# A change to a kernel

A Trainium2 kernel in Tile. Each change is traced through the code before it is run; then its result is given, and at the end why.

## The inputs

From the reference program:

~~~python
D_MODEL = 1024
BATCH = 1
SEQ = 256
DEPTH = 2
CHUNK = 64
Q_BLOCK = 128
P_DIM = 256
MLA_HEADS = 8
MLA_NOPE = 64
MLA_ROPE = 32
MLA_V = 64
Q_LORA = 256
KV_LORA = 256
ROPE_BASE = 10000.0
SB_HEADS = 8
SB_DIM = 64
FOX_HEADS = 16
FOX_DIM = 64
D_FF = ((-(-8 * D_MODEL // 3)) + 255) // 256 * 256
DEEPNORM_ALPHA = (2.0 * DEPTH) ** 0.25
DEEPNORM_BETA = (8.0 * DEPTH) ** -0.25
N_EVEN = (DEPTH + 1) // 2
N_ODD = DEPTH // 2
IN_A = Q_LORA + KV_LORA + MLA_ROPE
IN_B = 3 * SB_HEADS * SB_DIM
IN_C = 3 * FOX_HEADS * FOX_DIM + FOX_HEADS
MIX_A = MLA_HEADS * MLA_V + SB_HEADS * SB_DIM
MIX_C = FOX_HEADS * FOX_DIM
DEPTH_2 = 1
D_MIX = D_MODEL
RET_HEADS = 4
RET_DK = 128
RET_DV = 128
RET_CHUNK = 128
NSA_HEADS = 8
NSA_KV_GROUPS = 2
NSA_HPG = NSA_HEADS // NSA_KV_GROUPS
NSA_DH = 64
CMP_LEN = 32
CMP_STRIDE = 16
CMP_HID = 256
SEL_BLOCK = 64
SEL_TOPN = 16
WINDOW = 512
FORCED_SCORE = 1e9
ROPE_THETA = 10000.0
PEER_HEADS = 8
PEER_NKEYS = 128
PEER_TOPK = 16
PEER_DQ = 256
def setup_inputs(seed=0):
    out = dict(first_inputs(seed))
    for name, value in second_inputs(seed + 1).items():
        if name != "x":
            out[name + "_2"] = value
    return out
def setup_inputs(seed=0):
    import zlib
    import numpy as np
    out = dict(_drawn_inputs(seed))
    spreads = {}
    factors = {'a_q_norm': 8.0,
     'a_kv_norm': 8.0,
     'ple_b_gate': 8.0,
     'b_ada_2': 3.448,
     'g_norm_mix_2': 8.0,
     'pe_cmp_k_2': 8.0,
     'pe_cmp_v_2': 8.0,
     'w_cmp_k1_2': 3.569,
     'b_cmp_k1_2': 8.0,
     'w_cmp_k2_2': 3.546,
     'b_cmp_v1_2': 40.966,
     'g_norm_ffn_2': 7.647,
     'g_norm_final_2': 7.789}
    for name, (base, spread) in spreads.items():
        noise = np.random.default_rng([zlib.crc32(name.encode()), seed]).standard_normal(out[name].shape)
        drawn = base * np.exp(spread * noise) if base else spread * noise
        out[name] = __import__('jax').numpy.asarray(drawn.astype(out[name].dtype))
    for name, factor in factors.items():
        out[name] = (out[name] * factor).astype(out[name].dtype)
    return out
~~~

## The kernel

This version passes the check below. Parts that the changes do not touch are left out, as marked.

~~~python
import math
from contextlib import ExitStack
import numpy as np
import concourse.bass as bass
import concourse.tile as tile
from concourse import mybir
F32 = mybir.dt.float32
F32R = mybir.dt.float32r
BF = mybir.dt.bfloat16
U32 = mybir.dt.uint32
AF = mybir.ActivationFunctionType
ALU = mybir.AluOpType
# ... lines 13 to 17 left out
D = 1024
DFF = 2816
NF = DFF // 128
# ... lines 21 to 47 left out
def constants():
# ... lines 49 to 89 left out
    ab = np.zeros((32, 4))
# ... lines 91 to 99 left out
    cb = np.zeros((128, 4, 128))
# ... lines 101 to 105 left out
def feat(w, per):
    K, N = w.shape
    kc, nf = K // 128, N // 128
# ... lines 109 to 111 left out
def tokm(w, kper):
    K, N = w.shape
    return np.ascontiguousarray(
        w.reshape(K // 128 // kper, kper, 128, N).transpose(0, 2, 1, 3).reshape(K // 128 // kper, 128, kper * N))
def swap_half(a, axis=-1):
    x, y = np.split(a, 2, axis=axis)
    return np.concatenate([y, x], axis=axis)
def prep(z):
# ... lines 120 to 123 left out
    o["x_tm"] = np.ascontiguousarray(x.reshape(2, 128, D).transpose(1, 0, 2).reshape(128, 2 * D))
    o["x_T"] = np.ascontiguousarray(x.T.reshape(8, 128, 256).transpose(1, 0, 2).reshape(128, 2048))
    o["p_T"] = np.ascontiguousarray(z["p"][:, 0].transpose(0, 2, 1).reshape(2, 2, 128, 256)
                                    .transpose(0, 2, 1, 3).reshape(2, 128, 512))
    w = z["a_w_in"][0]
    cq, ckv, kr, sb = np.split(w, [256, 512, 544], axis=1)
    sb = sb.reshape(D, 3, 512)
    v = sb[:, 2]
    o["a_g0"] = tokm(np.concatenate([ckv, kr, v[:, :64]], 1), 4)
    o["a_g1"] = tokm(np.concatenate([cq, v[:, 64:160]], 1), 4)
    o["a_g2"] = tokm(v[:, 160:], 4)
    qk = np.stack([sb[:, 0].reshape(D, 4, 128), sb[:, 1].reshape(D, 4, 128)], 2).reshape(D, 1024)
    o["a_sb"] = feat(qk, 2)
    uq = z["a_w_uq"][0].reshape(256, 8, 96)
# ... lines 138 to 144 stand in the diff
    o["c_g0"] = tokm(np.concatenate([fl, v[:, :336]], 1), 4)
    o["c_g1"] = tokm(v[:, 336:688], 4)
    o["c_g2"] = tokm(v[:, 688:], 4)
    qk = np.stack([qkv[:, 0].reshape(D, 8, 128), qkv[:, 1].reshape(D, 8, 128)], 2).reshape(D, 2048)
    o["c_qk"] = feat(qk, 2)
    o["c_out"] = np.concatenate([tokm(z["c_w_out"][0][:, :512], 4), tokm(z["c_w_out"][0][:, 512:], 4)], 0)
    for l in range(2):
        w13 = np.stack([z["ffn_w1"][l].reshape(D, NF, 128), z["ffn_w3"][l].reshape(D, NF, 128)], 2).reshape(D, 2 * DFF)
        o[f"f13_{l}"] = feat(w13, 2)
        w2 = z["ffn_w2"][l]
        ch = np.zeros((2, 6, 128, 2048), np.float32)
        for h in range(2):
            k = 0
            for i, n in enumerate(W2C):
                ch[h, i, :, :n * 512] = tokm(w2[k * 128:(k + n) * 128, h * 512:(h + 1) * 512], n)[0]
                k += n
        o[f"f2_{l}"] = ch.reshape(12, 128, 2048)
        g = z["ple_w_gate"][l]
        o[f"pg_{l}"] = np.concatenate([tokm(g[:, :512], 4), tokm(g[:, 512:], 4)], 0)
        pp = z["ple_w_proj"][l]
        o[f"pp_{l}"] = tokm(pp, 2)
    o["ada"] = np.ascontiguousarray(z["w_ada_2"][0].reshape(4, 2, 128, 6, 1024).transpose(3, 0, 2, 1, 4).reshape(24, 128, 2048))
    w = z["w_in_2"][0]
    sp = np.split(w, np.cumsum([512, 512, 512, 512, 512, 128, 128, 128, 128, 128, 128]), axis=1)
# ... lines 169 to 175 stand in the diff
        o[f"cw2{n}"] = np.ascontiguousarray(z[f"w_cmp_{n}2_2"][0].reshape(2, 128, 64).transpose(1, 0, 2).reshape(128, 128))
    w = z["w_out_2"][0]
    nsa = w[512:].reshape(2, 4, 64, D).transpose(1, 0, 2, 3).reshape(512, D)
    w = np.concatenate([nsa, w[:512]], 0)
    o["m_out"] = np.concatenate([tokm(w[:, :512], 4), tokm(w[:, 512:], 4)], 0)
    o["pq"] = feat(z["w_peer_q_2"][0], 2)
    o["sk"] = np.ascontiguousarray(z["peer_subkeys_2"][0].reshape(16, 128, 128).transpose(2, 0, 1).reshape(128, 2048))
    dn = z["peer_down_2"][0].reshape(64, 2, 128, 8, 128).transpose(0, 4, 1, 3, 2)
    o["dn"] = np.ascontiguousarray(dn.reshape(64, 128, 2048))
    o["up"] = np.ascontiguousarray(z["peer_up_2"][0].reshape(64, 2, 128, 1024).transpose(0, 2, 1, 3).reshape(64, 128, 2048))
# ... lines 186 to 192 left out
        for nm in ("ln1", "ln2"):
# ... lines 194 to 206 left out
        for nm in ("ln1", "ln2"):
# ... lines 208 to 220 left out
def build(tc, nc, I, out, dbg=None):
    P = 128
    es = ExitStack()
    cp = es.enter_context(tc.tile_pool(name="cp", bufs=1))
    wp = es.enter_context(tc.tile_pool(name="wp", bufs=1))
    xp = es.enter_context(tc.tile_pool(name="xp", bufs=2))
    sp = es.enter_context(tc.tile_pool(name="sp", bufs=4))
    ps = es.enter_context(tc.tile_pool(name="ps", bufs=4, space=PSUM))
    dr = es.enter_context(tc.tile_pool(name="dr", bufs=1, space=DRAM))
    cnt = [0]
    def nm(s):
        cnt[0] += 1
        return f"{s}_{cnt[0]}"
    def acc():
        return ps.tile([P, 512], F32, tag="acc", name=nm("acc"))
    def mt():
        return ps.tile([P, 512], F32, tag="mt", name=nm("mt"))
# ... lines 238 to 241 left out
    def C(k, rows=P):
        c, o, w = CON[k]
        return cons[c][:rows, o:o + w]
    vec = cp.tile([P, NVEC], F32, name="vec")
    def V(k):
        o, w = VEC[k]
        return vec[:, o:o + w]
    epsln = cp.tile([P, 1], F32, name="epsln")
    eps6 = cp.tile([P, 1], F32, name="eps6")
# ... lines 251 to 254 left out
    def raw(src, n):
        r = wp.tile([P, 2048], F32, tag="wr", name=nm("wr"), bufs=4)
        nc.sync.dma_start(r[:, :n], src)
        return r
# ... lines 259 to 262 left out
            hi = wp.tile([P, 1024], F32R, tag="wh", name=nm("wh"), bufs=4)
# ... lines 264 to 269 left out
    def row(k, n=D):
        r = xp.tile([P, D], F32, tag="row", name=nm("row"), bufs=2)
# ... lines 272 to 274 left out
    def queued(inst):
        if pe_last[0] is not None:
            tc.add_manual_dep(inst.ins, pe_last[0].ins.name,
                              mybir.DependencyInfo(mybir.DependencyClass.NoSync, mybir.DependencyReason.DATA),
                              reason="order")
        pe_last[0] = inst
    def mm(o, l, r, start, stop):
        queued(nc.tensor.matmul(o, l, r, start=start, stop=stop))
    def tr(o, i):
        queued(nc.tensor.transpose(o, i, C("ident")))
    def mm3(o, lh, ll, rh, rl, first, last):
        mm(o, lh, rh, start=first, stop=False)
        mm(o, lh, rl, start=False, stop=False)
        mm(o, ll, rh, start=False, stop=last)
    def put_hl(h, l, src):
        nc.scalar.copy(h, src)
        nc.vector.tensor_sub(l, src, h.bitcast(F32))
    def dump(key, x):
        if dbg is not None and key in dbg:
            nc.sync.dma_start(dbg[key], x.rearrange("p a b -> p (a b)"))
    tp = es.enter_context(tc.tile_pool(name="tp", bufs=1))
    Z = {}
    def T_tiles(js, pool=None):
        pool = pool or tp
        return {j: (pool.tile([P, 2, 256], F32R, tag=f"xh{j}", name=nm("xh")),
                    pool.tile([P, 2, 256], F32R, tag=f"xl{j}", name=nm("xl"))) for j in js}
    def tsl(tt):
        return slice(tt * 128, (tt + 1) * 128)
    def csl(half):
        return slice(half * 512, (half + 1) * 512)
    def TX(T):
        def f(k, tt):
# ... lines 307 to 318 stand in the diff
                        mm3(banks[tt][:, :n], xh, xl, h[:, s], l[:, s], k == 0, k == K - 1)
# ... lines 320 to 327 stand in the diff
            for k in range(8):
                xh, xl = T[k // 2]
                mm3(b[:, a * 256:(a + 1) * 256], h[:, tsl(k)], l[:, tsl(k)], xh[:, k % 2], xl[:, k % 2], k == 0, k == 7)
        return b
    def rstd_of(var, eps, scale, shape):
        r = sp.tile(shape, F32, tag="rstd", name=nm("rstd"))
        nc.scalar.activation(r, var, AF.Sqrt, bias=eps, scale=scale)
        nc.vector.reciprocal(r, r)
        return r
    def transposed(src, g=None, b=None):
        T = T_tiles(range(4))
        for j in range(4):
            m = mt().rearrange("p (k t) -> p k t", k=2)
# ... lines 341 to 351 left out
    def layer_norm(r, key):
        grow, brow = row(key[:3] + "g" + key[3]), row(key[:3] + "b" + key[3])
        st = sp.tile([P, 2, 2, 6], F32, tag="st", name=nm("st"), bufs=2)
        mv = sp.tile([P, 2, 2], F32, tag="mv", name=nm("mv"))
        for tt in range(2):
            for hh in range(2):
                nc.vector.bn_stats(st[:, tt, hh], r[:, tt, csl(hh)])
            nc.vector.bn_aggr(mv[:, tt], st[:, tt])
        rs = rstd_of(mv[:, :, 1], epsln, 1.0, [P, 2])
        for tt in range(2):
            nc.vector.tensor_scalar(r[:, tt], r[:, tt], mv[:, tt, 0:1], rs[:, tt:tt + 1],
                                    op0=ALU.subtract, op1=ALU.mult)
        T = transposed(r, V(key[:3] + "g" + key[3]), V(key[:3] + "b" + key[3]))
        for tt in range(2):
# ... lines 366 to 375 stand in the diff
        def cb(tt, half, b):
            nc.vector.scalar_tensor_tensor(r[:, tt, csl(half)], x[:, tt, csl(half)], ROOT2, b, op0=ALU.mult, op1=ALU.add)
        return cb
    def logits(q, k, extra, mask):
        banks = []
        for j in range(2):
            b = mt()
            for qs, n in ((0, 128), (128, 256)):
                o = b[:, qs:qs + n]
                mm(o, q(j)[:, qs:qs + 128], k(j)[:, :n], start=True, stop=False)
                if extra is not None:
                    el, er = extra(j)
                    mm(o, el[:, qs:qs + 128], er[:, :n], start=False, stop=False)
                mm(o[:, n - 128:n], identb, mask, start=False, stop=True)
            banks.append(b)
        return banks
    def PT_tile():
        return Z["ap"].tile([P, 384], F32, tag="PT", name=nm("PT"), bufs=4)
    def transposeP(pt):
        outs = []
        for j in range(2):
            m = mt()
            for b in range(3):
                tr(m[:, tsl(b)], pt[:, j, tsl(b)])
            t = PT_tile()
            if j == 0:
                nc.scalar.copy(t, m[:, :384])
            else:
                nc.vector.tensor_copy(t, m[:, :384])
            outs.append(t)
        return outs
    def softmax_pair(q, k, scale, mask, extra=None, gate=None):
        banks = logits(q, k, extra, mask)
        pt = Z["ap"].tile([P, 2, 384], F32, tag="P", name=nm("P"), bufs=2)
        sm = sp.tile([P, 2, 2], F32, tag="sm", name=nm("sm"))
        for j in range(2):
            mx = sp.tile([P, 2], F32, tag="mx", name=nm("mx"))
            nc.vector.reduce_max(mx[:, 0:1], banks[j][:, 0:128], axis=AX.X)
            nc.vector.reduce_max(mx[:, 1:2], banks[j][:, 128:384], axis=AX.X)
            nc.vector.tensor_scalar(mx, mx, -scale, None, op0=ALU.mult)
            for c, s in ((0, slice(0, 128)), (1, slice(128, 384))):
                nc.scalar.activation(pt[:, j, s], banks[j][:, s], AF.Exp, bias=mx[:, c:c + 1], scale=scale,
                                     accum_out=sm[:, c, j:j + 1])
        nc.vector.reciprocal(sm, sm)
        if gate is not None:
            nc.vector.tensor_mul(sm, sm, gate)
# ... lines 422 to 428 stand in the diff
            mm(r[:, 0:256], v(0, j), PT[j][:, 0:256], start=start, stop=False)
            mm(r[:, 128:256], v(1, j), PT[j][:, 256:384], start=False, stop=stop)
# ... lines 431 to 436 stand in the diff
        return m
    ada = {}
    def ada_chunk(i, pool):
        g, k2 = divmod(i, 4)
        r = raw(I["ada"][i], 2048)
        if k2 == 0:
            ada["a"] = pool.tile([P, D], F32, tag="ada", name=nm("ada"))
        a = ada["a"]
        for kk in range(2):
            k = 2 * k2 + kk
            w = r[:, kk * D:(kk + 1) * D]
            if k == 0:
                nc.vector.tensor_scalar(a, w, sc[:, 0:1], None, op0=ALU.mult)
            else:
                nc.vector.scalar_tensor_tensor(a, w, sc[:, k:k + 1], a, op0=ALU.mult, op1=ALU.add)
        if k2 == 3:
            br = row("bga1" if g == 2 else "bga2") if g in (2, 5) else None
# ... lines 454 to 464 left out
    def ple_proj(l, pool):
        pr = pool.tile([P, 2, D], F32, tag="pr", name=nm("pr"))
        pt = pool.tile([P, 512], F32, tag="pT", name=nm("pT"))
# ... lines 468 to 472 left out
        for half in range(2):
# ... lines 474 to 479 left out
    def ffn_ple(x, l, ada_ids):
        with tc.tile_pool(name=f"ff{l}", bufs=1) as fp:
# ... lines 482 to 484 left out
            T = layer_norm(x, f"ln1{l}")
# ... lines 486 to 496 left out
            cb = residual(x, r)
            def Tg(k, tt):
                return gh[:, k, tsl(tt)], gl[:, k, tsl(tt)]
            for half in range(2):
                token_major(Tg, [I[f"f2_{l}"][half * 6 + i, :, :W2C[i] * 512] for i in range(6)], W2C, 512,
                            lambda tt, b, half=half: cb(tt, half, b), K=NF)
            br = row(f"pleb{l}")
            T = layer_norm(r, f"ln2{l}")
# ... lines 505 to 516 left out
    T = T_tiles(range(4))
# ... lines 518 to 521 left out
    identb = bmask(cp, "ident")
# ... lines 523 to 525 left out
    with tc.tile_pool(name="a0", bufs=1) as hp:
        load_con(hp, "con0")
        nc.sync.dma_start(x.rearrange("p a b -> p (a b)"), I["x_tm"])
        kT = hp.tile([P, 8, 256], F32, name="kT")
        qT = hp.tile([P, 8, 256], F32, name="qT")
        va = hp.tile([P, 2, 512], F32, name="va")
        vsb = hp.tile([P, 2, 512], F32, name="vsb")
        oT = T_tiles(range(4), hp)
        negones = hp.tile([P, P], F32, name="negones")
        nc.gpsimd.memset(negones, -1.0)
        mchunk, mpast = bmask(hp, "chunk"), bmask(hp, "pastT")
        with tc.tile_pool(name="a0p", bufs=1) as pp0:
            kr = pp0.tile([P, 2, 128], F32, name="kr")
            nc.gpsimd.memset(kr, 0.0)
            xn_kv, xn_q = [None] * 2, [None] * 2
            def rms_half(b):
# ... lines 542 to 544 left out
                rs = rstd_of(ss, eps6, 1.0 / 256, [P, 1])
# ... lines 546 to 562 left out
            def cb2(tt, b):
                nc.scalar.copy(vsb[:, tt, 160:512], b[:, :352])
            def small_T(xn, g, tag):
                m = mt().rearrange("p (k t) -> p k t", k=2)
                for tt in range(2):
                    for kk in range(2):
                        tr(m[:, kk, tsl(tt)], xn[tt][:, tsl(kk)])
                t = sp.tile([P, 2, 256], F32, tag="tT", name=nm("tT"), bufs=2)
                h = pp0.tile([P, 2, 256], F32R, tag=tag + "h", name=nm("cTh"))
                l = pp0.tile([P, 2, 256], F32R, tag=tag + "l", name=nm("cTl"))
                for kk in range(2):
                    nc.vector.tensor_scalar(t[:, kk], m[:, kk], g[:, kk:kk + 1], None, op0=ALU.mult)
                put_hl(h, l, t)
                return h, l
            def head_feat(w, cT, done):
                for hq in range(4):
                    b = acc()
                    h, l = w[hq // 2]
                    for a in range(2):
                        for k in range(2):
                            s = tsl((2 * (hq % 2) + a) * 2 + k)
                            mm3(b[:, a * 256:(a + 1) * 256], h[:, s], l[:, s], cT[0][:, k], cT[1][:, k], k == 0, k == 1)
                    done(hq, b.rearrange("p (a t) -> p a t", a=2))
            group8(T, "a_g0", 352, cb0)
            group8(T, "a_g1", 352, cb1)
            kvT = small_T(xn_kv, V("kvn"), "kv")
            mkr = mt()
            for tt in range(2):
                tr(mkr[:, tsl(tt)], kr[:, tt])
            for a in range(8):
                if a % 2:
# ... lines 594 to 599 stand in the diff
                b = acc()
                for wi in range(2):
                    h = w[wi][0].rearrange("p (a k n) -> p a k n", a=4, k=2)
                    l = w[wi][1].rearrange("p (a k n) -> p a k n", a=4, k=2)
                    o = b[:, wi * 256:(wi + 1) * 256].rearrange("p (a n) -> p a n", a=4)
                    for k in range(2):
# ... lines 606 to 661 stand in the diff
        load_con(hp, "con1")
        mcaus = bmask(hp, "causal")
        oT = T_tiles(range(4), hp)
        vf = hp.tile([P, 2, D], F32, name="vf")
        lf = hp.tile([P, 2, 32], F32, name="lf")
        bfr = row("misc")
        ap = hp
        Z["ap"] = hp
        def cbf0(tt, b):
            t = sp.tile([P, 3, 16], F32, tag="lft", name=nm("lft"))
            nc.vector.tensor_add(t[:, 0], b[:, 0:16], bfr[:, 0:16])
            nc.scalar.activation(t[:, 1], t[:, 0], AF.Abs)
            nc.scalar.activation(t[:, 1], t[:, 1], AF.Exp, scale=-1.0)
            nc.scalar.activation(t[:, 1], t[:, 1], AF.Ln, bias=1.0)
            for d in range(2):
# ... lines 677 to 683 stand in the diff
        ab = C("foxab", 32)
        dk = hp.tile([32, 256], F32, name="dk")
# ... lines 686 to 698 stand in the diff
            nc.vector.tensor_copy(qk[:, 1], b[:, 256:])
# ... lines 700 to 712 stand in the diff
        sq = sp.tile([P, D], BF, tag="sqd", name=nm("sqd"), bufs=1)
        ss = sp.tile([P, 2], F32, tag="ss2", name=nm("ss2"))
        for tt in range(2):
            nc.scalar.activation(sq, x[:, tt], AF.Square, accum_out=ss[:, tt:tt + 1])
        rs = rstd_of(ss, eps6, 1.0 / D, [P, 2])
        xn = new_x()
        for tt in range(2):
            nc.vector.tensor_scalar(xn[:, tt], x[:, tt], rs[:, tt:tt + 1], None, op0=ALU.mult)
        return transposed(xn, am[:, i], modT[:, 2 * i])
    def ctab(k, tt):
        return C(k).rearrange("p (t d) -> p t d", t=2)[:, tt]
    with tc.tile_pool(name="a2", bufs=1) as hp:
        Z["ap"] = hp
        load_con(hp, "conM")
        mcaus = bmask(hp, "causal2")
        for i, g in ((0, "gmix"), (1, "gffn")):
            nc.vector.scalar_tensor_tensor(am[:, i], modT[:, 2 * i + 1], 1.0, V(g), op0=ALU.add, op1=ALU.mult)
        T = rms_T(x, 0)
# ... lines 731 to 740 left out
        ksw = hp.tile([P, 2, 2, 128], F32, name="ksw")
        vsw = hp.tile([P, 2, 2, 128], F32, name="vsw")
        gate = hp.tile([P, 2, 24], F32, name="gate")
        nqr = hp.tile([P, 2, 512], F32, tag="m4b", name="nqr")
        sg = hp.tile([P, 2, 512], F32, name="sg")
        rqk = [hp.tile([P, 2, 512], F32, tag=f"rqk{i}", name=f"rqk{i}") for i in range(2)]
        rv = hp.tile([P, 2, 512], F32, name="rv")
        def cbm0(tt, b):
# ... lines 749 to 752 left out
        def cbm1(tt, b):
            for d in range(2):
                nc.scalar.copy(kvc[:, 1, tt, :, d], b[:, 0:128].rearrange("p (g d) -> p g d", g=2))
            nc.scalar.copy(vsw[:, tt].rearrange("p a n -> p (a n)"), b[:, 128:384])
            nc.scalar.activation(gate[:, tt], b[:, 384:408], AF.Sigmoid)
        def cbm2(tt, b):
            A, Bt = rope_tm(b, 8, 64, ctab("nsac", tt), ctab("nsas", tt))
            nc.gpsimd.tensor_add(nqr[:, tt].rearrange("p (h d) -> p h d", h=8), A, Bt)
        def cbm3(tt, b):
            nc.scalar.activation(sg[:, tt], b, AF.Silu)
        def cbrope(dst):
            def f(tt, b):
                A, Bt = rope_tm(b, 4, 128, ctab("retc", tt), ctab("rets", tt))
                nc.gpsimd.tensor_add(dst[:, tt].rearrange("p (h d) -> p h d", h=4), A, Bt)
# ... lines 767 to 775 stand in the diff
                tr(m[:, tsl(i)], s)
            nc.scalar.copy(dst, m[:, :len(srcs) * 128])
        mrow = row("misc")
        kcb = hp.tile([P, 4, 128], F32, name="kcb")
        vcb = hp.tile([P, 4, 128], F32, name="vcb")
# ... lines 781 to 787 stand in the diff
                for tt in range(2):
                    tr(m[:, g, tsl(tt)], kvc[:, n, tt, g].rearrange("p a d -> p (a d)"))
            nc.scalar.copy(c2[0:64], m[0:64])
            nc.vector.tensor_copy(c2[64:128, :, 0:255], m[64:128, :, 1:256])
            blk = hp.tile([P, 16, 2, 16], F32, tag="blk", name=nm("blk"))
            nc.gpsimd.memset(blk, 0.0)
# ... lines 794 to 817 stand in the diff
                for j in range(4):
                    nc.vector.tensor_mul(kcb[:, j], m[:, :128], C("cblk")[:, tsl(j)])
            else:
                for k in range(2):
                    mm(m[:, :64], hidT[:, k], w2[:, k], start=(k == 0), stop=(k == 1))
                for j in range(4):
# ... lines 824 to 836 stand in the diff
            s = hp.tile([P, 8, 16], F32, tag="cs", name=nm("cs"), bufs=2)
            nc.vector.tensor_add(s, m.rearrange("p (h n) -> p h n", h=8),
                                 C("cmask")[:, None, tt * 16:(tt + 1) * 16].to_broadcast([P, 8, 16]))
            mx = sp.tile([P, 8], F32, tag="cmx", name=nm("cmx"))
            nc.vector.reduce_max(mx, s, axis=AX.X)
            nc.vector.tensor_scalar(mx, mx, -1e20, None, op0=ALU.max)
            nc.vector.tensor_sub(s, s, mx[:, :, None].to_broadcast([P, 8, 16]))
            nc.scalar.activation(s, s, AF.Exp, scale=0.125)
            sm = sp.tile([P, 8], F32, tag="csm", name=nm("csm"))
            nc.vector.reduce_sum(sm, s, axis=AX.X)
            nc.vector.tensor_scalar(sm, sm, float(np.finfo(np.float32).tiny), None, op0=ALU.max)
            nc.vector.reciprocal(sm, sm)
# ... lines 849 to 915 stand in the diff
    T = rms_T(x, 1)
    pp = es.enter_context(tc.tile_pool(name="pp", bufs=1))
    slotT = pp.tile([P, 3, 256], F32, name="slotT")
    NE, NST = 64, 17
    store = {}
    nxt = [0]
    def more_down(lo_eng=None):
        e = nxt[0]
        nxt[0] += 1
        b = feat_pair(T, I["dn"][e], bank=mt, lo_eng=lo_eng)
# ... lines 926 to 928 left out
    with tc.tile_pool(name="rp", bufs=1) as rp:
# ... lines 930 to 954 left out
        for tt in range(2):
# ... lines 956 to 972 left out
            ab_ = rp.tile([P, 4, 128], U32, tag="ab", name=nm("ab"))
# ... lines 974 to 1008 left out
        for tt in range(2):
# ... lines 1010 to 1016 left out
    mp_ = es.enter_context(tc.tile_pool(name="mp", bufs=2))
# ... lines 1018 to 1021 left out
        stg = mp_.tile([P, P, 16], F32, tag="sg", name=nm("stg"), bufs=3)
        for q4 in range(4):
            t = ch * 16 + q4 * 4
            R = mp_.tile([P, 4, P], F32, tag="pt", name=nm("R"), bufs=3)
# ... lines 1026 to 1045 left out
    for e in range(NE):
        if e % 4 == 0:
            G = mp_.tile([P, 16, 8, 16], F32, tag="sg", name=nm("G"), bufs=3)
# ... lines 1049 to 1052 left out
        pt = mp_.tile([P, 2, 256], F32, tag="pt", name=nm("pt"), bufs=3)
# ... lines 1054 to 1070 left out
    for tt in range(2):
        for half in range(2):
# ... lines 1073 to 1076 left out
    rs = rstd_of(ss, eps6, 1.0 / D, [P, 2])
    for tt in range(2):
# ... lines 1079 to 1081 left out
def kernel(**inputs):
# ... lines 1083 to 1086 left out
    ins = {k: nc.dram_tensor(k, v.shape, mybir.dt.from_np(v.dtype), kind="ExternalInput").ap() for k, v in arrays.items()}
# ... lines 1088 to 1092 left out
~~~

## The check

Each version is built for the chip and then run in the instruction-level simulator with its race detector on. The run must end, and the outputs must be finite and agree with the reference within bounds. A version can fail by a data race, a semaphore race, a deadlock, NaN or inf, wrong values, a read of memory that it has not written, or a refusal by the build. The simulator fills memory that was never written with NaN and refuses most reads of bytes that still belong to an earlier tile. Tile gives a tile its slot at its first write; tiles of one tag take their slots in the order in which the code first writes them, while other ready work may be reordered; a deadlock over slots is found when the kernel is built. The race detector takes semaphore waits and drains, with what follows from them, as order. Queue order serves between TensorE's matmuls and transposes, except in the row-tile case below; on another engine it does not order a compute instruction's write after an earlier compute instruction's read, whatever the distance. It also counts as data races, when nothing orders them, two engines on one PSUM bank and 32-partition quadrant, reads included; two matmuls from different row tiles of one tiling mode into one bank and quadrant; and two Pool instructions in which different Q7 cores both read or both write the same 16 partitions, the cores being counted from each operand's start partition. A wait on an engine's compute instruction covers its earlier compute instructions. Most reads of SBUF or PSUM bytes last written under another tensor's name are refused, padding included.

## Change 1, to the kernel above

~~~diff
--- before.py
+++ after.py
@@ -138,7 +138,8 @@
     uq = np.concatenate([uq, swap_half(uq[:, :, 64:])], 2).reshape(256, 1024)
     o["a_uq"] = feat(uq, 8)
     o["a_ukv"] = feat(z["a_w_ukv"][0], 8)
-    o["a_out"] = np.concatenate([tokm(z["a_w_out"][0][:, :512], 4), tokm(z["a_w_out"][0][:, 512:], 4)], 0)
+    w = z["a_w_out"][0].reshape(8, 128, D)[[0, 1, 2, 4, 5, 6, 3, 7]].reshape(D, D)
+    o["a_out"] = np.concatenate([tokm(w[:, :512], 4), tokm(w[:, 512:], 4)], 0)
     w = z["c_w_in"][0]
     qkv, fl = w[:, :3072].reshape(D, 3, 1024), w[:, 3072:]
     v = qkv[:, 2]
@@ -169,7 +170,7 @@
     rq, rk, rv, rg, nq, kc, vc, ks, vs, kw, vw, gt = sp
     gt = gt.reshape(D, 8, 3)
     nq = np.stack([nq[:, :256].reshape(D, 4, 64), nq[:, 256:].reshape(D, 4, 64)], 2).reshape(D, 512)
-    for i, a in enumerate([np.concatenate([kc, ks, kw], 1), np.concatenate([vc, vs, vw, gt.reshape(D, 24)], 1), nq, rg, rq, rk, rv]):
+    for i, a in enumerate([np.concatenate([kc, ks, kw], 1), np.concatenate([vc, vs, vw, gt.reshape(D, 24)], 1), nq, rq, rk, rv, rg]):
         o[f"m_g{i}"] = tokm(a, 4)
     for n in "kv":
         o[f"cw1{n}"] = np.ascontiguousarray(z[f"w_cmp_{n}1_2"][0].reshape(16, 128, 256).transpose(1, 0, 2).reshape(128, 4096))
@@ -307,12 +308,14 @@
             h, l = T[k // 2]
             return h[:, k % 2, tsl(tt)], l[:, k % 2, tsl(tt)]
         return f
-    def token_major(T, srcs, widths_kc, n, cb, K=8):
+    def token_major(T, srcs, widths_kc, n, cb, K=8, hook=None):
         banks = [acc(), acc()]
         k = 0
         for src, kc in zip(srcs, widths_kc):
             for h, l in load(src, kc * n, 2 * n):
                 for kk in range(2):
+                    if hook and k in hook:
+                        hook[k]()
                     s = slice(kk * n, (kk + 1) * n)
                     for tt in range(2):
                         xh, xl = T(k, tt)
@@ -320,8 +323,8 @@
                     k += 1
         for tt in range(2):
             cb(tt, banks[tt])
-    def group8(T, name, n, cb):
-        token_major(TX(T), [I[name][0], I[name][1]], [4, 4], n, cb)
+    def group8(T, name, n, cb, hook=None):
+        token_major(TX(T), [I[name][0], I[name][1]], [4, 4], n, cb, hook=hook)
     def feat_pair(T, src, bank=None, lo_eng=None):
         b = (bank or acc)()
         for a, (h, l) in enumerate(load(src, 2048, 1024, lo_eng)):
@@ -366,10 +369,10 @@
             nc.gpsimd.tensor_mul(r[:, tt], r[:, tt], grow)
             nc.gpsimd.tensor_add(r[:, tt], r[:, tt], brow)
         return T
-    def halves(T, name, cb):
+    def halves(T, name, cb, hook=None):
         for half in range(2):
             token_major(TX(T), [I[name][2 * half], I[name][2 * half + 1]], [4, 4], 512,
-                        lambda tt, b, half=half: cb(tt, half, b))
+                        lambda tt, b, half=half: cb(tt, half, b), hook=None if half else hook)
     def new_x():
         return xp.tile([P, 2, D], F32, tag="x", name=nm("x"))
     def residual(x, r):
@@ -422,7 +425,7 @@
         for j in range(2):
             nc.vector.tensor_scalar(pt[:, j, :128], pt[:, j, :128], sm[:, 0, j:j + 1], None, op0=ALU.mult)
             nc.vector.tensor_scalar(pt[:, j, 128:], pt[:, j, 128:], sm[:, 1, j:j + 1], None, op0=ALU.mult)
-        return transposeP(pt)
+        return pt
     def pv(o, PT, v, start=True, stop=True):
         for j in range(2):
             r = o[j * 64:(j + 1) * 64]
@@ -431,6 +434,9 @@
     def finish_pair(oT, kc, o):
         h, l = oT[kc // 2]
         put_hl(h[:, kc % 2], l[:, kc % 2], o)
+    def act_set(i):
+        nc.scalar.add_instruction(mybir.InstLoadActFuncSet(
+            name=nc.get_next_instruction_name(), act_func_set_id=i, engine=mybir.EngineType.Activation, ins=[], outs=[]))
     def bmask(pool, k):
         m = pool.tile([P, P], BF, name=nm("mask"))
         nc.vector.tensor_copy(m, C(k))
@@ -594,6 +600,8 @@
                     nc.scalar.copy(kT[64:128, a], mkr[64:128, :256])
                 else:
                     nc.vector.tensor_copy(kT[64:128, a], mkr[64:128, :256])
+            group8(T, "a_g2", 352, cb2)
+            qcT = small_T(xn_q, V("qn"), "q")
             w = load(I["a_ukv"][0], 2048, 1024)
             head_feat(w, kvT, lambda hq, b: nc.scalar.copy(kT[0:64, 2 * hq:2 * hq + 2], b[0:64]))
             for tt in range(2):
@@ -606,56 +614,78 @@
                         mm3(o, kvT[0][:, k, tsl(tt)], kvT[1][:, k, tsl(tt)],
                             h[:, :, k, 64:128], l[:, :, k, 64:128], k == 0, k == 1)
                 nc.scalar.copy(va[:, tt], b)
-            qcT = small_T(xn_q, V("qn"), "q")
             head_feat(load(I["a_uq"][0], 2048, 1024), qcT,
                       lambda hq, b: nc.vector.tensor_mul(qT[:, 2 * hq:2 * hq + 2], b,
                                                          C("mlatab")[:, None, :].to_broadcast([P, 2, 256])))
-            group8(T, "a_g2", 352, cb2)
         with tc.tile_pool(name="a0a", bufs=2) as ap:
             Z["ap"] = ap
-            def mla_pair(j):
-                PT = softmax_pair(lambda a: qT[:, 2 * j + a], lambda a: kT[:, 2 * j + a], 96.0 ** -0.5, mchunk)
-                o = mt()[:, :256]
-                pv(o, PT, lambda kb, a: va[:, kb, (2 * j + a) * 64:(2 * j + a + 1) * 64])
-                finish_pair(oT, j, o)
-            def sb_pair(j, qk):
-                att = []
-                for a in range(2):
-                    m = mt()
-                    q, k = qk[a * 64:(a + 1) * 64, 0], qk[a * 64:(a + 1) * 64, 1]
-                    mm(m[:, 0:256], k[:, 0:128], q, start=True, stop=True)
-                    mm(m[:, 256:384], k[:, 128:256], q[:, 128:256], start=True, stop=True)
-                    e = ap.tile([P, 384], F32, tag="sbe", name=nm("sbe"))
-                    s = ap.tile([P, 384], F32, tag="sbs", name=nm("sbs"))
-                    nc.scalar.activation(e, m[:, :384], AF.Abs)
-                    nc.scalar.activation(e, e, AF.Exp, scale=-1.0)
-                    nc.scalar.activation(e, e, AF.Ln, bias=1.0)
-                    nc.vector.scalar_tensor_tensor(s, m[:, :384], 0.0, e, op0=ALU.max, op1=ALU.add)
-                    sd = s.rearrange("p (c t) -> p c t", c=3)[:, 0::2]
-                    nc.vector.tensor_mul(sd, sd, C("past01")[:, None, :].to_broadcast([P, 2, 128]))
-                    m2 = mt()
-                    mm(m2[:, 0:256], k[:, 0:128], q, start=True, stop=False)
-                    mm(m2[:, 0:128], identb, mpast, start=False, stop=False)
-                    mm(m2[:, 0:256], C("negtri"), s[:, 0:256], start=False, stop=False)
-                    mm(m2[:, 128:256], negones, s[:, 256:384], start=False, stop=True)
-                    mm(m2[:, 256:384], k[:, 128:256], q[:, 128:256], start=True, stop=False)
-                    mm(m2[:, 256:384], identb, mpast, start=False, stop=False)
-                    mm(m2[:, 256:384], C("negtri"), s[:, 256:384], start=False, stop=True)
-                    t = PT_tile()
-                    nc.scalar.activation(t, m2[:, :384], AF.Exp)
-                    att.append(t)
-                o = mt()[:, :256]
-                pv(o, att, lambda kb, a: vsb[:, kb, (2 * j + a) * 64:(2 * j + a + 1) * 64])
-                finish_pair(oT, 4 + j, o)
-            for j in range(4):
+            PS, ATT, SBS, QK = {}, {}, {}, {}
+            slot = {("a", 0): 0, ("a", 1): 1, ("a", 2): 2, ("b", 0): 3, ("b", 1): 4, ("b", 2): 5, ("a", 3): 6, ("b", 3): 7}
+            def proj(j):
                 b = feat_pair(T, I["a_sb"][j])
                 qk = ap.tile([P, 2, 256], F32, tag="qk", name=nm("qk"))
                 nc.scalar.activation(qk[:, 0], b[:, :256], AF.Copy, scale=0.125)
                 nc.vector.tensor_copy(qk[:, 1], b[:, 256:])
-                mla_pair(j)
-                sb_pair(j, qk)
-        r = new_x()
-        halves(oT, "a_out", residual(x, r))
+                QK[j] = qk
+            def mla_logits(j):
+                PS[j] = softmax_pair(lambda a: qT[:, 2 * j + a], lambda a: kT[:, 2 * j + a], 96.0 ** -0.5, mchunk)
+            def mla_pv(j, PT):
+                o = acc()[:, :256]
+                pv(o, PT, lambda kb, a: va[:, kb, (2 * j + a) * 64:(2 * j + a + 1) * 64])
+                finish_pair(oT, slot["a", j], o)
+            def sb_z(m, j, a, last):
+                q, k = QK[j][a * 64:(a + 1) * 64, 0], QK[j][a * 64:(a + 1) * 64, 1]
+                mm(m[:, 0:256], k[:, 0:128], q, start=True, stop=last)
+                mm(m[:, 256:384], k[:, 128:256], q[:, 128:256], start=False, stop=last)
+            def sb_soft(j):
+                SBS[j] = []
+                ms = [mt(), mt()]
+                es_ = []
+                for a in range(2):
+                    sb_z(ms[a], j, a, True)
+                for a in range(2):
+                    e = ap.tile([P, 384], F32, tag="sbe", name=nm("sbe"))
+                    s = ap.tile([P, 384], F32, tag="sbs", name=nm("sbs"))
+                    nc.scalar.activation(e, ms[a][:, :384], AF.Abs)
+                    nc.scalar.activation(e, e, AF.Exp, scale=-1.0)
+                    nc.scalar.activation(e, e, AF.Ln, bias=1.0)
+                    nc.vector.scalar_tensor_tensor(s, ms[a][:, :384], 0.0, e, op0=ALU.max, op1=ALU.add)
+                    sd = s.rearrange("p (c t) -> p c t", c=3)[:, 0::2]
+                    nc.vector.tensor_mul(sd, sd, C("past01")[:, None, :].to_broadcast([P, 2, 128]))
+                    SBS[j].append(s)
+            def sb_att(j):
+                ATT[j] = []
+                for a in range(2):
+                    s = SBS[j][a]
+                    m2 = mt()
+                    sb_z(m2, j, a, False)
+                    for o in (0, 256):
+                        mm(m2[:, o:o + 128], identb, mpast, start=False, stop=False)
+                    mm(m2[:, 128:256], negones, s[:, 256:384], start=False, stop=False)
+                    mm(m2[:, 0:384], C("negtri"), s, start=False, stop=True)
+                    t = PT_tile()
+                    nc.scalar.activation(t, m2[:, :384], AF.Exp)
+                    ATT[j].append(t)
+            def sb_pv(j):
+                o = acc()[:, :256]
+                pv(o, ATT[j], lambda kb, a: vsb[:, kb, (2 * j + a) * 64:(2 * j + a + 1) * 64])
+                finish_pair(oT, slot["b", j], o)
+            act_set(6)
+            proj(0)
+            mla_logits(0)
+            sb_soft(0)
+            for j in range(4):
+                if j < 3:
+                    proj(j + 1)
+                PT = transposeP(PS[j])
+                sb_att(j)
+                mla_pv(j, PT)
+                if j < 3:
+                    mla_logits(j + 1)
+                    sb_soft(j + 1)
+                    sb_pv(j)
+            r = new_x()
+            halves(oT, "a_out", residual(x, r), hook={6: lambda: sb_pv(3)})
     x = ffn_ple(r, 0, list(range(0, 12)))
     T = transposed(x)
     with tc.tile_pool(name="a1", bufs=1) as hp:
@@ -677,7 +707,13 @@
                 nc.vector.scalar_tensor_tensor(lf[:, tt, d * 16:(d + 1) * 16], t[:, 0], 0.0, t[:, 1],
                                                op0=ALU.min, op1=ALU.subtract)
             nc.scalar.copy(vf[:, tt, 0:336], b[:, 16:352])
+        def cbf(o, n):
+            def f(tt, b):
+                nc.scalar.copy(vf[:, tt, o:o + n], b[:, :n])
+            return f
+        act_set(6)
         group8(T, "c_g0", 352, cbf0)
+        group8(T, "c_g1", 352, cbf(336, 352))
         m = mt()[:32]
         mm(m[:, 0:256], lf[:, 0], C("cumu"), start=True, stop=False)
         mm(m[:, 128:256], lf[:, 1], C("cumu")[:, :128], start=False, stop=True)
@@ -686,13 +722,9 @@
         dq = hp.tile([32, 256], F32, name="dq")
         nc.vector.tensor_scalar(dk, m[:, 0:256], ab[:, 0:1], ab[:, 1:2], op0=ALU.mult, op1=ALU.add)
         nc.vector.tensor_scalar(dq, m[:, 0:256], ab[:, 2:3], ab[:, 3:4], op0=ALU.mult, op1=ALU.add)
-        def cbf(o, n):
-            def f(tt, b):
-                nc.scalar.copy(vf[:, tt, o:o + n], b[:, :n])
-            return f
-        group8(T, "c_g1", 352, cbf(336, 352))
         group8(T, "c_g2", 336, cbf(688, 336))
-        for j in range(8):
+        QK, PS = {}, {}
+        def proj(j):
             b = feat_pair(T, I["c_qk"][j])
             qk = hp.tile([P, 2, 256], F32, tag="qk", name=nm("qk"), bufs=2)
             nc.scalar.copy(qk[:, 0], b[:, :256])
@@ -700,13 +732,25 @@
             dl = hp.tile([32, 2, 256], F32, tag="dl", name=nm("dl"), bufs=2)
             for a in range(2):
                 nc.gpsimd.tensor_scalar(dl[:, a], dq, C("foxsel", 32)[:, 2 * j + a:2 * j + a + 1], None, op0=ALU.mult)
-            PT = softmax_pair(lambda a: qk[a * 64:(a + 1) * 64, 0], lambda a: qk[a * 64:(a + 1) * 64, 1], 0.125,
-                              mcaus, extra=lambda a: (dl[:, a], dk))
-            o = mt()[:, :256]
+            QK[j] = qk, dl
+        def fox_logits(j):
+            qk, dl = QK.pop(j)
+            PS[j] = softmax_pair(lambda a: qk[a * 64:(a + 1) * 64, 0], lambda a: qk[a * 64:(a + 1) * 64, 1], 0.125,
+                                 mcaus, extra=lambda a: (dl[:, a], dk))
+        def fox_pv(j, PT):
+            o = acc()[:, :256]
             pv(o, PT, lambda kb, a: vf[:, kb, (2 * j + a) * 64:(2 * j + a + 1) * 64])
             finish_pair(oT, j, o)
+        proj(0)
+        fox_logits(0)
+        for j in range(7):
+            proj(j + 1)
+            PT = transposeP(PS.pop(j))
+            fox_logits(j + 1)
+            fox_pv(j, PT)
         r = new_x()
-        halves(oT, "c_out", residual(x, r))
+        halves(oT, "c_out", residual(x, r),
+               hook={4: lambda: PS.update(t=transposeP(PS.pop(7))), 7: lambda: fox_pv(7, PS.pop("t"))})
     x = ffn_ple(r, 1, list(range(12, 24)))
     am = cp.tile([P, 2, 8], F32, name="am")
     def rms_T(x, i):
@@ -767,9 +811,6 @@
             return f
         def cbv(tt, b):
             nc.scalar.copy(rv[:, tt], b)
-        group8(T, "m_g0", 384, cbm0)
-        group8(T, "m_g1", 408, cbm1)
-        group8(T, "m_g2", 512, cbm2)
         def tr4(dst, srcs):
             m = mt()
             for i, s in enumerate(srcs):
@@ -781,7 +822,8 @@
         nqT = hp.tile([P, 4, 256], F32, name="nqT")
         kswT = hp.tile([P, 2, 256], F32, name="kswT")
         pcT = hp.tile([P, 256], F32, name="pcT")
-        for n, name in enumerate("kv"):
+        BLK, HID = {}, {}
+        def blocks(n):
             c2 = hp.tile([P, 2, 256], F32, tag="c2", name=nm("c2"))
             m = mt().rearrange("p (g t) -> p g t", g=2)
             for g in range(2):
@@ -794,24 +836,32 @@
             for g in range(2):
                 base = c2[:, g]
                 win = bass.AP(tensor=base.tensor, offset=base.offset, ap=[base.ap[0], [2, 16], [16, 15]])
-                nc.vector.tensor_add(blk[:, :, g, :15], win, V("pe" + name)[:, :, None].to_broadcast([P, 16, 15]))
-            b = acc()[:, :256]
+                nc.vector.tensor_add(blk[:, :, g, :15], win, V("pe" + "kv"[n])[:, :, None].to_broadcast([P, 16, 15]))
+            BLK[n] = blk
+        def hidden(n):
+            b = acc()[:32, :256]
             for hh in range(2):
-                w1 = raw(I["cw1" + name][:, hh * 2048:(hh + 1) * 2048], 2048).rearrange("p (i n) -> p i n", i=8)
+                w1 = raw(I["cw1" + "kv"[n]][:, hh * 2048:(hh + 1) * 2048], 2048).rearrange("p (i n) -> p i n", i=8)
                 for i in range(8):
-                    lt = hp.tile([P, 2, 4, 16], F32, tag="blkx", name=nm("blkx"), bufs=2)
-                    nc.gpsimd.tensor_copy(lt, blk[:, hh * 8 + i, :, None, :].to_broadcast([P, 2, 4, 16]))
-                    mm(b, lt.rearrange("p a r n -> p (a r n)"), w1[:, i], start=(hh == 0 and i == 0),
-                                     stop=(hh == 1 and i == 7))
-            hid = hp.tile([P, 256], F32, tag="hid", name=nm("hid"))
-            nc.vector.tensor_add(hid, b, mrow[:, 256 * (n + 1):256 * (n + 2)])
+                    mm(b, BLK[n][:, hh * 8 + i].rearrange("p g n -> p (g n)"), w1[:, i],
+                       start=(hh == 0 and i == 0), stop=(hh == 1 and i == 7))
+            hid = hp.tile([32, 256], F32, tag="hid", name=nm("hid"))
+            nc.vector.tensor_add(hid, b, mrow[:32, 256 * (n + 1):256 * (n + 2)])
             nc.scalar.activation(hid, hid, AF.Gelu_apprx_tanh)
+            HID[n] = hid
+        def compressed(n):
+            hid = HID[n]
             hidT = hp.tile([P, 2, 128], F32, tag="hidT", name=nm("hidT"))
-            tr4(hidT.rearrange("p a n -> p (a n)"), [hid[:, :128], hid[:, 128:]])
+            m = mt()
+            for a in range(2):
+                queued(nc.tensor.transpose(m[:, a * 32:(a + 1) * 32], hid[:, tsl(a)], C("ident")[:32, :32]))
+            for a in range(2):
+                nc.scalar.copy(hidT[:, a].rearrange("p (g j n) -> p g j n", g=2, j=4),
+                               m[:, a * 32:(a + 1) * 32].rearrange("p (g n) -> p g n", g=2)[:, :, None, :].to_broadcast([P, 2, 4, 16]))
             w2 = hp.tile([P, 2, 64], F32, tag="cw2", name=nm("cw2"))
-            nc.sync.dma_start(w2.rearrange("p a n -> p (a n)"), I["cw2" + name])
+            nc.sync.dma_start(w2.rearrange("p a n -> p (a n)"), I["cw2" + "kv"[n]])
             m = mt()
-            if name == "k":
+            if n == 0:
                 for g in range(2):
                     for k in range(2):
                         mm(m[g * 64:(g + 1) * 64, :128], w2[:, k], hidT[:, k], start=(k == 0), stop=(k == 1))
@@ -824,13 +874,9 @@
                     for g in range(2):
                         nc.vector.tensor_scalar(vcb[:, j, g * 64:(g + 1) * 64], m[:, :64],
                                                 C("csel")[:, 4 * g + j:4 * g + j + 1], None, op0=ALU.mult)
-        for j2 in range(2):
-            tr4(nqT[:, 2 * j2:2 * j2 + 2].rearrange("p a t -> p (a t)"),
-                [nqr[:, tt, tsl(2 * j2 + a)] for a in range(2) for tt in range(2)])
-        tr4(kswT.rearrange("p a t -> p (a t)"), [ksw[:, tt, a] for a in range(2) for tt in range(2)])
         gv = gate.rearrange("p t (g j c) -> p t g j c", g=2, c=3)
-        mp = mt()
-        for tt in range(2):
+        CS = {}
+        def cmp_logits(tt):
             m = mt()[:, :128]
             for j in range(4):
                 mm(m, nqT[:, j, tsl(tt)], kcb[:, j], start=(j == 0), stop=(j == 3))
@@ -849,67 +895,127 @@
             smv = sm.rearrange("p (g j) -> p g j", g=2)
             nc.vector.tensor_mul(smv, smv, gv[:, tt, :, :, 0])
             nc.vector.tensor_mul(s, s, sm[:, :, None].to_broadcast([P, 8, 16]))
-            tr(mp[:, tsl(tt)], s.rearrange("p h n -> p (h n)"))
-        nc.scalar.copy(pcT, mp[:, :256])
+            CS[tt] = s
+        def cmp_T():
+            m = mt()
+            for tt in range(2):
+                tr(m[:, tsl(tt)], CS[tt].rearrange("p h n -> p (h n)"))
+            nc.scalar.copy(pcT, m[:, :256])
         oT = T_tiles(range(2), hp)
-        def nsa_pair(j):
-            o = acc()[:, :256]
-            mm(o, vcb[:, j], pcT, start=True, stop=False)
-            for br in range(2):
-                PT = softmax_pair(lambda a: nqT[a * 64:(a + 1) * 64, j], lambda a: kswT[a * 64:(a + 1) * 64, br], 0.125,
-                                  mcaus, gate=gv[:, :, :, j, 1 + br])
-                pv(o, PT, lambda kb, a: vsw[:, kb, br, a * 64:(a + 1) * 64], start=False, stop=br == 1)
-            finish_pair(oT, j, o)
-        group8(T, "m_g3", 512, cbm3)
-        nsa_pair(0)
-        group8(T, "m_g4", 512, cbrope(rqk[0]))
-        nsa_pair(1)
-        group8(T, "m_g5", 512, cbrope(rqk[1]))
-        nsa_pair(2)
-        group8(T, "m_g6", 512, cbv)
-        nsa_pair(3)
-        rT = [hp.tile([P, 4, 256], F32, tag=f"m4{c}", name=nm("rT")) for c in "ab"]
-        for i in range(2):
+        PS, OB = {}, {}
+        def nsa_logits(u):
+            j, br = divmod(u, 2)
+            PS[u] = softmax_pair(lambda a: nqT[a * 64:(a + 1) * 64, j], lambda a: kswT[a * 64:(a + 1) * 64, br], 0.125,
+                                 mcaus, gate=gv[:, :, :, j, 1 + br])
+        def nsa_pv(u, PT):
+            j, br = divmod(u, 2)
+            if br == 0:
+                OB[j] = acc()[:, :256]
+            pv(OB[j], PT, lambda kb, a: vsw[:, kb, br, a * 64:(a + 1) * 64], start=br == 0, stop=False)
+            if br == 1:
+                mm(OB[j], vcb[:, j], pcT, start=False, stop=True)
+                finish_pair(oT, j, OB.pop(j))
+        rT = []
+        y = None
+        py = []
+        def ret_T(i):
+            rT.append(hp.tile([P, 4, 256], F32, tag=f"m4{'ab'[i]}", name=nm("rT")))
             for j2 in range(2):
                 tr4(rT[i][:, 2 * j2:2 * j2 + 2].rearrange("p a t -> p (a t)"),
                     [rqk[i][:, tt, tsl(2 * j2 + a)] for a in range(2) for tt in range(2)])
-        y = hp.tile([P, 2, 512], F32, tag="rqk0", name="y")
-        py = [acc(), acc()]
-        for h_ in range(4):
+        RS = {}
+        def ret_scores(h_):
             m = mt()
             mm(m[:, 0:256], rT[1][:, h_, :128], rT[0][:, h_], start=True, stop=True)
             mm(m[:, 256:384], rT[1][:, h_, 128:], rT[0][:, h_, 128:], start=True, stop=True)
-            t = PT_tile()
+            if h_ == 2:
+                RS["t"] = xp.tile([P, 2, 512], F32, tag="row", name=nm("RS"), bufs=2)
+            t = RS["t"][:, h_ - 2] if h_ >= 2 else hp.tile([P, 512], F32, tag=("c2", "blk")[h_], name=nm("RS"))
             dm = C("dmat")[:, h_ * 256:(h_ + 1) * 256]
             nc.vector.tensor_mul(t[:, 0:256], m[:, 0:256], dm)
             nc.vector.tensor_mul(t[:, 256:384], m[:, 256:384], dm[:, :128])
-            s = tsl(h_)
+            RS[h_] = t
+        def ret_pv(h_):
+            s, t = tsl(h_), RS.pop(h_)
             mm(py[0][:, s], t[:, 0:128], rv[:, 0, s], start=True, stop=True)
             mm(py[1][:, s], t[:, 128:256], rv[:, 0, s], start=True, stop=False)
             mm(py[1][:, s], t[:, 256:384], rv[:, 1, s], start=False, stop=True)
-        for tt in range(2):
-            st = sp.tile([P, 4, 6], F32, tag="rst", name=nm("rst"), bufs=2)
-            mv = sp.tile([P, 4, 2], F32, tag="rmv", name=nm("rmv"), bufs=2)
+        def ret_norm():
+            y = hp.tile([P, 2, 512], F32, tag="rqk0", name="y")
+            for tt in range(2):
+                st = sp.tile([P, 4, 6], F32, tag="rst", name=nm("rst"), bufs=2)
+                mv = sp.tile([P, 4, 2], F32, tag="rmv", name=nm("rmv"), bufs=2)
+                for h_ in range(4):
+                    nc.vector.bn_stats(st[:, h_], py[tt][:, tsl(h_)])
+                    nc.vector.bn_aggr(mv[:, h_], st[:, h_])
+                rs = rstd_of(mv[:, :, 1], eps6, 1.0, [P, 4])
+                for h_ in range(4):
+                    nc.vector.tensor_scalar(y[:, tt, tsl(h_)], py[tt][:, tsl(h_)], mv[:, h_, 0:1], rs[:, h_:h_ + 1],
+                                            op0=ALU.subtract, op1=ALU.mult)
+                nc.vector.tensor_mul(y[:, tt], y[:, tt], sg[:, tt])
+            return y
+        def ret_out(y):
+            oT.update(T_tiles((2, 3)))
+            for j2 in range(2):
+                m = mt()
+                for a in range(2):
+                    for tt in range(2):
+                        tr(m[:, tsl(2 * a + tt)], y[:, tt, tsl(2 * j2 + a)])
+                put_hl(*oT[2 + j2], m.rearrange("p (a t) -> p a t", a=2))
+        group8(T, "m_g0", 384, cbm0)
+        group8(T, "m_g1", 408, cbm1)
+        blocks(0)
+        group8(T, "m_g2", 512, cbm2)
+        hidden(0)
+        blocks(1)
+        tr4(kswT.rearrange("p a t -> p (a t)"), [ksw[:, tt, a] for a in range(2) for tt in range(2)])
+        for j2 in range(2):
+            tr4(nqT[:, 2 * j2:2 * j2 + 2].rearrange("p a t -> p (a t)"),
+                [nqr[:, tt, tsl(2 * j2 + a)] for a in range(2) for tt in range(2)])
+        compressed(0)
+        hidden(1)
+        nsa_logits(0)
+        cmp_logits(0)
+        cmp_logits(1)
+        def step(u):
+            def f():
+                PT = transposeP(PS.pop(u))
+                if u < 7:
+                    nsa_logits(u + 1)
+                nsa_pv(u, PT)
+            return f
+        def first():
+            compressed(1)
+            PT = transposeP(PS.pop(0))
+            cmp_T()
+            nsa_logits(1)
+            nsa_pv(0, PT)
+        group8(T, "m_g3", 512, cbrope(rqk[0]), hook={4: first})
+        step(1)()
+        group8(T, "m_g4", 512, cbrope(rqk[1]), hook={4: step(2)})
+        step(3)()
+        ret_T(0)
+        group8(T, "m_g5", 512, cbv, hook={4: step(4)})
+        step(5)()
+        ret_T(1)
+        py += [acc(), acc()]
+        def late():
+            ret_scores(2)
+            ret_scores(3)
+            step(6)()
             for h_ in range(4):
-                nc.vector.bn_stats(st[:, h_], py[tt][:, tsl(h_)])
-                nc.vector.bn_aggr(mv[:, h_], st[:, h_])
-            rs = rstd_of(mv[:, :, 1], eps6, 1.0, [P, 4])
-            for h_ in range(4):
-                nc.vector.tensor_scalar(y[:, tt, tsl(h_)], py[tt][:, tsl(h_)], mv[:, h_, 0:1], rs[:, h_:h_ + 1],
-                                        op0=ALU.subtract, op1=ALU.mult)
-            nc.vector.tensor_mul(y[:, tt], y[:, tt], sg[:, tt])
-        oT.update(T_tiles((2, 3)))
-        for j2 in range(2):
-            m = mt()
-            for a in range(2):
-                for tt in range(2):
-                    tr(m[:, tsl(2 * a + tt)], y[:, tt, tsl(2 * j2 + a)])
-            put_hl(*oT[2 + j2], m.rearrange("p (a t) -> p a t", a=2))
+                ret_pv(h_)
+        ret_scores(0)
+        ret_scores(1)
+        group8(T, "m_g6", 512, cbm3, hook={4: late})
+        y = ret_norm()
+        step(7)()
         xm = new_x()
         def cbo(tt, half, b):
             t = hp.tile([P, 512], F32, tag="ropeA", name=nm("mo"), bufs=2)
             nc.vector.tensor_mul(t, b, ga[:, 0, csl(half)])
             nc.vector.tensor_add(xm[:, tt, csl(half)], t, x[:, tt, csl(half)])
+        ret_out(y)
         halves(oT, "m_out", cbo)
     x = xm
     dump("x4", x)
~~~

### Trace

1. Hunks in order.
- `a_out`: row blocks permuted to `[0,1,2,4,5,6,3,7]`.
- `m_g3..6`: order becomes rq, rk, rv, rg.
- `token_major`, `group8`, `halves`: new `hook`, run before step k while `banks` (tag `acc`) are open.
- `softmax_pair` returns `pt` (tag `P`, bufs 2); callers transpose.
- `act_set`: table load on ScalarE.
- `a_g2` and `qcT` moved earlier.
- Layer 0 attention pipelined; `o` moves from `mt` to `acc`; `slot` map; hook at k=6.
- FOX: `c_g1` moved; pipelined; hooks at k=4 and 7.
- Compression split into `blocks`, `hidden` (32 partitions), `compressed`.
- NSA and retention interleaved by hooks; `OB`, `py` on `acc`; `RS` on tags `c2`, `blk`, `row`.

2. PSUM budget. `ps` has `bufs=4` and two tags, `acc` and `mt`, each `[P, 512]` fp32, one bank. That is 4 + 4 = 8 banks, so at most four `acc` tiles are live. `queued` chains every matmul and transpose to `pe_last`, so TensorE work keeps code order. A hook's matmuls therefore precede the rest of the enclosing group.

3. Does the `a_out` permutation match `slot`? Position 3 holds old block 4 (b0), and `slot["b",0]` is 3. Positions 4, 5 hold blocks 5, 6 (b1, b2). Position 6 holds block 3 (a3), position 7 block 7 (b3). All eight agree. The order rq, rk, rv, rg matches `cbrope(rqk[0])`, `cbrope(rqk[1])`, `cbv`, `cbm3`.

4. Layer 0 slots by trip.
- `qk` (2): `proj(1)` runs with QK[0] live. `proj(2)` needs QK[0] free, last read in `sb_att(0)`, a trip earlier.
- `PT` (4): `transposeP` takes 2 and `sb_att` 2. `mla_pv(j)` and `sb_pv(j)` read all four before the next trip.
- `sbs` (2): `sb_att(j)` reads both before `sb_soft(j+1)` writes.
- `P` (2): PS[j] is transposed before `mla_logits(j+1)`.
- j=3: ATT[3] stays live until the hook at k=6. There `acc` holds two banks plus `o`, three of four. `finish_pair(oT, 7, o)` writes slot 7 ahead of its read at k=7, and `halves` is now inside pool `ap`.

5. Is `start=False` on the second matmul of `sb_z` safe? The Trainium skill, page "PSUM — Partial Sum Buffer", states that the first matmul's flag clears the written-bits of the whole bank on the quadrants it writes, and that a later unflagged matmul overwrites where bits are clear. The first matmul writes 128 partitions, columns 0:256, with `start=True`. In `sb_att`, where `last` is False, columns 256:384 are thus overwritten. In `sb_att` the later terms add onto set bits across 0:384. The two 64-row tiles a=0 and a=1 go to different `mt` tiles, hence different banks.

6. FOX. `qk` and `dl` (2 each): QK[j] is read by `fox_logits(j)` before `proj(j+2)`. After j=6, PS[7] remains. The hook at k=4 transposes it, and the hook at k=7 writes `oT` slot 7 just ahead of that step's `mm3`. `acc` peaks at three. `lf` is written by `cbf0` before the `cumu` matmuls, and `vf` is complete before the loop.

7. Compression. `blk` and `hid` have one slot each. `hidden(0)` reads BLK[0] before `blocks(1)` writes; `compressed(0)` reads HID[0] before `hidden(1)` writes. `blk` is memset whole before its `:15` writes. The transposes read `hid[:, tsl(a)]`, `[32,128]`, with a `[32,32]` identity, both from partition 0, so one row tile. `kcb` is written before `cmp_logits`; `vcb` and `pcT` are written in `first`, before the read in `nsa_pv(1)`. In `nsa_pv`, `start=True` for j=0 and j=1 covers partitions 0:64 and 64:128, separate quadrants, and the final 128-partition matmul adds.

8. Borrowed tags. `RS` on `c2` and `blk` is 512 fp32, equal to 2·256 and 16·2·16, and both earlier tiles are finished by `hidden(1)`. `RS["t"]` is 1024 fp32 on `row` (2 slots), where `mrow` is last read in `hidden(1)`. `m4b` passes from `nqr` after the `nqT` transposes. The earlier owner of `m4a` is left out.

9. `acc` count through the NSA schedule.
- `m_g3`: two banks, then `first` writes OB[0]: three. The callbacks free the banks; `step(1)` finishes OB[0]: zero.
- `m_g4` with `step(2)`, then `step(3)`: peak three, back to zero.
- `m_g5` with `step(4)`, then `step(5)`: the same.
- `py += [acc(), acc()]` writes nothing yet, so takes no slot.
- `m_g6`, k=0: both banks are first written: two.
- k=4, `late`: `step(6)` has `divmod(6, 2) = (3, 0)`, so `OB[3] = acc()[:, :256]` is written: three.
- `ret_pv(0)`: `mm(py[0][:, s], ...)` is the fourth; `mm(py[1][:, s], ...)` needs a fifth.

10. Can any of the four be released before that write?
- The two banks still need the matmuls of k=4..7 and then `cbm3`. Those matmuls are chained behind `ret_pv`.
- OB[3] is last read in `step(7)`, after its br=1 matmuls, also later in the chain.
- `py[0]` receives `ret_pv(1..3)` and is read in `ret_norm`, after the group.

Every release depends on a TensorE instruction queued after the first write of `py[1]`, and that write waits for a release. The cycle is closed on every schedule. The old code created `py` after all groups and after `nsa_pair(3)`, when no other `acc` tile was live.

11. Remaining places. `ret_norm` reads `sg` after `cbm3`, and `y` takes `rqk0` after `ret_T(0)`. `ret_out` takes `xh2`, `xh3` after the last read of `T` in `m_g6`. No hook calls `load`, so the `wh` count within a group is unchanged. The moved `a_g2` group writes `vsb` earlier than before; the allocation of `xn_q` is left out. On how the builder treats the hand-added `act_set` instruction, the Trainium skill does not say. The SBUF total cannot be formed.

12. Weighing. The fifth live `acc` tile in `late` is certain from the printed lines: four slots, forced TensorE order, and no release ahead of `py[1]`. A slot deadlock is found at build time, so it comes before any fault of the run. A refusal over `act_set` or space is possible but not shown. The build is expected to stop with a deadlock over `acc` slots at the first write of `py[1]`.

Verdict before the run: it deadlocks (chance of passing: 3 in 100).

### Result

The version deadlocked.

~~~text
DeadlockException: Deadlock detected!
Tile wh_1456_8596 (needed by I-8598, InstTensorCopy from kernel.py::266) is waiting for a slot of tag 'wh' of pool 'wp' (bufs=4); all of that tag's slots are held by wh_1413_8379, wh_1415_8383, wh_1451_8562, wh_1453_8566.
Tile acc_1400_8328 (needed by I-8446, InstMatmult from kernel.py::283) is waiting for a slot of tag 'acc' of pool 'ps' (bufs=4); all of that tag's slots are held by acc_1399_8327, acc_1405_8341, acc_1406_8342, acc_1430_8440.
Tile wr_1506_8851 (needed by I-8852, InstDMACopy from kernel.py::258) is waiting for a slot of tag 'wr' of pool 'wp' (bufs=4); all of that tag's slots are held by wr_1455_8594, wr_1464_8636, wr_1469_8670, wr_1497_8783.
If the tiles on a line above must be live at the same time, raise bufs= for their tag or give some of them another tag.
  line 1195, in kernel: with tile.TileContext(nc) as tc:
~~~

## Why change 1 failed

Another version passed the same check. Against the failing version:

~~~diff
--- before.py
+++ after.py
@@ -636,7 +636,7 @@
             def sb_z(m, j, a, last):
                 q, k = QK[j][a * 64:(a + 1) * 64, 0], QK[j][a * 64:(a + 1) * 64, 1]
                 mm(m[:, 0:256], k[:, 0:128], q, start=True, stop=last)
-                mm(m[:, 256:384], k[:, 128:256], q[:, 128:256], start=False, stop=last)
+                mm(m[:, 256:384], k[:, 128:256], q[:, 128:256], start=last, stop=last)
             def sb_soft(j):
                 SBS[j] = []
                 ms = [mt(), mt()]
@@ -998,16 +998,16 @@
         group8(T, "m_g5", 512, cbv, hook={4: step(4)})
         step(5)()
         ret_T(1)
-        py += [acc(), acc()]
+        ret_scores(0)
+        ret_scores(1)
         def late():
             ret_scores(2)
             ret_scores(3)
             step(6)()
-            for h_ in range(4):
-                ret_pv(h_)
-        ret_scores(0)
-        ret_scores(1)
         group8(T, "m_g6", 512, cbm3, hook={4: late})
+        py += [acc(), acc()]
+        for h_ in range(4):
+            ret_pv(h_)
         y = ret_norm()
         step(7)()
         xm = new_x()
@@ -1015,8 +1015,7 @@
             t = hp.tile([P, 512], F32, tag="ropeA", name=nm("mo"), bufs=2)
             nc.vector.tensor_mul(t, b, ga[:, 0, csl(half)])
             nc.vector.tensor_add(xm[:, tt, csl(half)], t, x[:, tt, csl(half)])
-        ret_out(y)
-        halves(oT, "m_out", cbo)
+        halves(oT, "m_out", cbo, hook={4: lambda: ret_out(y)})
     x = xm
     dump("x4", x)
     T = rms_T(x, 1)
~~~

Tag `acc` has four slots (`bufs=4`), and `late` needs five tiles live at once. The message shows `acc_1400_8328` waiting on `acc_1399_8327`, `acc_1405_8341`, `acc_1406_8342` and `acc_1430_8440`.

The `nm` counter identifies them. `py += [acc(), acc()]` gives 1399 and 1400. `ret_scores(0)` and `ret_scores(1)` use four names, so `banks` of `m_g6` are 1405 and 1406. The tile 1430 is `OB[3]` from `step(6)`, the only `acc` tile created after the banks and written before `py[1]`.

The rule comes from the code and the message: a tile waits at its first write for a free slot, and `queued` keeps TensorE work in code order. `mm(py[1][:, s], ...)` in `ret_pv(0)` is the fifth first write. The banks need k=4..7 and `cbm3`, `OB[3]` needs `step(7)`, and `py[0]` needs `ret_pv(1)` to `ret_pv(3)` and `ret_norm`. All lie behind the blocked matmul. The `wh` and `wr` waits are likely its backlog; `load` is mostly left out.

In the original kernel `py` was first written after `m_g6` and `nsa_pair(3)`, when no other `acc` tile was live.

The repair moves the `ret_pv` loop out of `late`, and `py += [acc(), acc()]` from before it, to after `group8(T, "m_g6", ...)`. The banks are then released by `cbm3`, which needs only earlier matmuls, leaving `OB[3]` and both `py` tiles, three of four. This cures the cycle. The other differences, `start=last` in `sb_z` and `ret_out` as a hook of `m_out`, use no `acc` slot. Because of the first, the passing run does not test the `start=False` of step 5 in `sb_soft`.

On a chip. The build stops while the instructions are being ordered, so no program exists and nothing reaches a chip.

The trace in hindsight. Steps 9 and 10 decided it: two banks, `OB[3]` and `py[0]` hold the four slots, and `py[1]` is the fifth. The message's four holders and its waiting tile fit that count.

The passing version keeps `act_set`, so the doubt of steps 11 and 12 about a refusal over it is settled. Steps 8 and 11 flagged left-out lines: the earlier owner of `m4a` and the allocation of `xn_q`. Step 11's remark on the `wh` count rested on the mostly unprinted `load`. The value and race checks of steps 3 to 8 are not run for this version, since the build stopped.

To carry over. When a hook moves matmuls into an open accumulation group and TensorE order is chained, count the tiles of the PSUM tag live at each first write against `bufs`. If all slots are held, check that some holder's release does not depend on a matmul queued after that write.
